# A change to a kernel

A Trainium2 kernel in Tile for eight cores. Each change is traced through the code before it is run; then its result is given, and at the end why.

## The inputs

From the reference program:

~~~python
D_MODEL = 1024
BATCH = 1
SEQ = 1024
DEPTH = 1
N_META = 16
CHUNK = 64
GDN_HEADS = 8
GDN_DK = 128
GDN_DV = 128
GDN_CONV = 4
RET_HEADS = 4
RET_DK = 256
RET_DV = 256
D_FF = 2816
FFN_CONV = 3
ROPE_BASE = 10000.0
EPS = 1e-6
GDN_QK = GDN_HEADS * GDN_DK
GDN_V = GDN_HEADS * GDN_DV
RET_QK = RET_HEADS * RET_DK
RET_V = RET_HEADS * RET_DV
IN_WIDTHS = (GDN_QK, GDN_QK, GDN_V, GDN_V, GDN_HEADS, GDN_HEADS,
             RET_QK, RET_QK, RET_V, RET_V, D_MODEL, D_MODEL)
D_IN = sum(IN_WIDTHS)
SPLIT_IDX = tuple(int(i) for i in np.cumsum(IN_WIDTHS)[:-1])
kernel_name = 'hybrid_gdn_retention_convffn_meta'
_drawn_inputs = setup_float32
def setup_float32(seed: int = 0) -> dict:
    key = jax.random.key(0)
    ks = jax.random.split(key, 16)
    f32 = jnp.float32
    nrm = lambda k, shape, s: jax.random.normal(k, shape, f32) * s
    dt = jnp.exp(jax.random.uniform(ks[6], (DEPTH, GDN_HEADS), f32, math.log(1e-3), math.log(1e-1)))
    return {
        'x': nrm(ks[0], (BATCH, SEQ, D_MODEL), 1.0),
        'meta': nrm(ks[1], (N_META, D_MODEL), 1.0),
        'norm1': 1.0 + nrm(ks[2], (DEPTH, D_MODEL), 0.02),
        'w_in': nrm(ks[3], (DEPTH, D_MODEL, D_IN), D_MODEL ** -0.5),
        'gdn_conv_w': nrm(ks[4], (DEPTH, GDN_CONV, 2 * GDN_QK + GDN_V), GDN_CONV ** -0.5),
        'gdn_a_log': jnp.log(jax.random.uniform(ks[5], (DEPTH, GDN_HEADS), f32, 1.0, 16.0)),
        'gdn_dt_bias': dt + jnp.log(-jnp.expm1(-dt)),
        'gdn_norm': 1.0 + nrm(ks[7], (DEPTH, GDN_DV), 0.02),
        'w_out': nrm(ks[8], (DEPTH, D_MODEL, D_MODEL), D_MODEL ** -0.5),
        'norm2': 1.0 + nrm(ks[9], (DEPTH, D_MODEL), 0.02),
        'w_ffn_up': nrm(ks[10], (DEPTH, D_MODEL, 2 * D_FF), D_MODEL ** -0.5),
        'ffn_conv_w': nrm(ks[11], (DEPTH, FFN_CONV, 2 * D_FF), FFN_CONV ** -0.5),
        'ffn_conv_b': nrm(ks[12], (DEPTH, 2 * D_FF), 0.02),
        'w_ffn_down': nrm(ks[13], (DEPTH, D_FF, D_MODEL), D_FF ** -0.5),
        'norm_f': 1.0 + nrm(ks[14], (D_MODEL,), 0.02),
    }
def setup_float32(seed=0):
    import zlib
    import numpy as np
    out = dict(_drawn_inputs(seed))
    spreads = {}
    factors = {'norm1': 3.116, 'gdn_norm': 8.0, 'norm2': 10.973, 'ffn_conv_b': 22.117, 'norm_f': 23.601}
    for name, (base, spread) in spreads.items():
        noise = np.random.default_rng([zlib.crc32(name.encode()), seed]).standard_normal(out[name].shape)
        drawn = base * np.exp(spread * noise) if base else spread * noise
        out[name] = __import__('jax').numpy.asarray(drawn.astype(out[name].dtype))
    for name, factor in factors.items():
        out[name] = (out[name] * factor).astype(out[name].dtype)
    return out
def setup_inputs():
    return {k: jnp.asarray(v).astype(jnp.bfloat16) for k, v in setup_float32(0).items()}
~~~

## The kernel

This version passes the check below. Parts that the changes do not touch are left out, as marked.

~~~python
import ml_dtypes
import numpy as np
import concourse.bass as bass
from concourse import mybir
from concourse.kernels.custom_comms.mesh import (
    tile_mesh_alltoall_device,
)
from concourse.replica_groups import (
    CoreAddress,
    get_dma_mask_from_physical,
    logical_to_physical_core_id,
)
BF = mybir.dt.bfloat16
F32 = mybir.dt.float32
AF = mybir.ActivationFunctionType
AL = mybir.AluOpType
AX = mybir.AxisListType
NPBF = ml_dtypes.bfloat16
NM = 16
L = 1040
HALF = 528
D = 1024
KT = 8
FF = 2816
NFF = 22
EPS = 1e-6
# ... lines 27 to 41 left out
def chunk(n):
    return (0, NM) if n == 0 else (NM + 128 * (n - 1), 128)
def make_tables():
# ... lines 45 to 50 left out
    cb = np.stack([np.asarray(m, np.float32) for m in consts], 1).astype(NPBF)
# ... lines 52 to 54 left out
    rope = np.stack([np.cos(ang), np.sin(ang)], 1).astype(NPBF)
    pc = np.zeros((8, 128, 32), np.float64)
    mini = np.zeros((8, NM, NM), np.float32)
    for core in range(8):
        r, hf = core // 2, core % 2
        lg = np.log(1.0 - 2.0 ** (-5.0 - r))
        for n in range(5):
            c0, cn = chunk(n)
# ... lines 63 to 71 left out
        ss, cc = q[:, None], q[None, :]
        mini[core] = (ss <= cc) if hf == 0 else -1.0 * (ss > cc)
    return cb, rope, pc.astype(np.float32), mini.astype(NPBF)
def kernel(tc, ins, outs):
    nc = tc.nc
    V, S, G, T = nc.vector, nc.scalar, nc.gpsimd, nc.tensor
# ... lines 78 to 80 left out
    rope_d = nc.inline_tensor(rope_np, name="rope_tab")
    pc_d = nc.inline_tensor(pc_np, name="pc_tab")
    mini_d = nc.inline_tensor(mini_np, name="mini_tab")
    pid = nc.partition_id()
    hf = pid % 2
    rh = pid // 2
    q4 = pid // 4
    x2 = ins["x"][0]
    wi = ins["w_in"][0].rearrange("(k p) c -> p k c", p=128)
    from contextlib import ExitStack
    es = ExitStack()
    with es:
        ps = es.enter_context(tc.tile_pool(name="ps", bufs=2, space=bass.MemoryType.PSUM))
        cst = es.enter_context(tc.tile_pool(name="cst", bufs=1))
        big = es.enter_context(tc.tile_pool(name="big", bufs=1))
        mh = cst.tile([128, 5], F32, name="mh")
        V.memset(mh[:], -0.5)
# ... lines 98 to 113 stand in the diff
        mask2 = cb[:, 4:6, :]
        m1 = cb[:, 6:8, :]
        lmask = cb[:, 8:14, :]
        pc = cst.tile([128, 32], F32, name="pc")
        mini = cst.tile([NM, NM], BF, name="mini")
        eps = cst.tile([128, 1], F32, name="eps")
        V.memset(eps[:], EPS)
# ... lines 121 to 124 left out
        nfb = cst.tile([128, 1024], BF, name="nfb")
        colA = cst.tile([128, 28], F32, name="colA")
        n1, n2, cw = colA[:, 0:8], colA[:, 8:16], colA[:, 16:28]
        stB = cst.tile([88, 2, 128], BF, name="stB")
        fcol = cst.tile([128, 4, 44], F32, name="fcol")
        hnT = big.tile([128, KT, L], BF, name="hnT", tag="H")
# ... lines 131 to 138 left out
        def load_ff(pool, i, gate=None):
# ... lines 140 to 145 left out
            for h_ in range(2):
                c0 = h_ * FF + i * 256
# ... lines 148 to 153 left out
        with mx:
            m = mx.enter_context(tc.tile_pool(name="mx", bufs=1))
            wk = mx.enter_context(tc.tile_pool(name="wk", bufs=2))
            wk1 = mx.enter_context(tc.tile_pool(name="wk1", bufs=1))
            w2p = mx.enter_context(tc.tile_pool(name="w2p", bufs=5))
            sx = ExitStack()
            xp = sx.enter_context(tc.tile_pool(name="xp", bufs=9))
            xq = sx.enter_context(tc.tile_pool(name="xq", bufs=2))
# ... lines 162 to 165 left out
            def load_x(i):
                t = xp.tile([128, D], BF, name="xt", tag="xt")
                if i == 0:
                    nc.sync.dma_start(out=t[0:NM, :], in_=ins["meta"][:, :])
                else:
                    nc.sync.dma_start(out=t[:], in_=x2[128 * (i - 1):128 * i, :])
                return t
# ... lines 173 to 181 stand in the diff
                pt = pb([128, KT, 128], "pt", "pr")
                for k in range(KT):
                    T.transpose(pt[:, k, 0:cn], xs[0:cn, k * 128:(k + 1) * 128], ident[0:cn, 0:cn])
                V.tensor_tensor(hnT[:, :, c0:c0 + cn], pt[:, :, 0:cn], n1.unsqueeze(2).to_broadcast([128, KT, cn]), AL.mult)
            offs = [0, 1024, 2048, 3072, 8208]
            LD = nc.sync.dma_start
            LD(out=cb[:, 0:1, :], in_=cb_d[:, 0:1, :])
# ... lines 189 to 198 stand in the diff
            LD(out=pc[:], in_=pc_d[bass.ds(pid, 1), :, :].rearrange("a p c -> p (a c)"))
            LD(out=hd8[:, 0, :], in_=ins["gdn_a_log"][0].partition_broadcast(128))
            LD(out=hd8[:, 1, :], in_=ins["gdn_dt_bias"][0].partition_broadcast(128))
            LD(out=wqkv[0], in_=wi[:, :, bass.ds(pid * 128 + offs[0], 128)])
            LD(out=wqkv[1], in_=wi[:, :, bass.ds(pid * 128 + offs[1], 128)])
            LD(out=cb[:, 1:6, :], in_=cb_d[:, 1:6, :])
            LD(out=wqkv[2], in_=wi[:, :, bass.ds(pid * 128 + offs[2], 128)])
            LD(out=gnb[:], in_=ins["gdn_norm"][0].partition_broadcast(128))
            LD(out=mini[:], in_=mini_d[bass.ds(pid, 1), :, :].rearrange("a p c -> p (a c)"))
            LD(out=cb[:, 6:14, :], in_=cb_d[:, 6:14, :])
            psA = pb([128, 16], "psA", "pr")
            T.transpose(psA[:], stA[:], ident[0:16, 0:16])
            V.tensor_copy(colA[:, 0:16], psA[:])
            gz = m.tile([128, 9, 256], BF, name="gz", tag="Tz")
# ... lines 213 to 215 left out
            for n in range(9):
                norm_tile(n, xts[n])
                if n == 2:
                    diag = m.tile([128, 12, 128], BF, name="diag", tag="Td")
                    psC = pb([128, 12], "psC", "pr")
                    T.transpose(psC[:], stC[:], ident[0:12, 0:12])
                    V.tensor_copy(cw, psC[:])
# ... lines 223 to 229 stand in the diff
                last_gate = S.activation(gz[0:cn, n, 128:256], pg[0:cn, 128:256], AF.Tanh, scale=0.5)
                V.tensor_copy(gab[0:cn, n, :, :], pg[0:cn, 256:272].rearrange("p (a b) -> p a b", a=2))
            oh = pc[:, 15:23]
            V.tensor_tensor(gab[:], gab[:], oh.unsqueeze(1).unsqueeze(1).to_broadcast([128, 9, 2, 8]), AL.mult)
            zz = m.tile([128, 9, 2], F32, name="zz")
            V.tensor_reduce(zz[:], gab[:], AX.X, AL.add)
            hsel = m.tile([128, 2, 8], F32, name="hsel")
            V.tensor_tensor(hsel[:], hd8[:], oh.unsqueeze(1).to_broadcast([128, 2, 8]), AL.mult)
            hs = m.tile([128, 2], F32, name="hs")
            V.tensor_reduce(hs[:], hsel[:], AX.X, AL.add)
            z = m.tile([128, 2, 9], F32, name="z")
            V.tensor_scalar(z[:, 0, :], zz[:, :, 0], hs[:, 1:2], None, AL.add)
# ... lines 242 to 247 left out
            tb = table("natural_log_exp_and_others", last_gate)
# ... lines 249 to 251 left out
            S.activation(az2[:], az[:, 0:18].rearrange("p (a b) -> p a b", a=2), AF.Ln, bias=1.0)
            sp = m.tile([128, 2, 9], F32, name="sp")
            V.scalar_tensor_tensor(sp[:], z[:], 0.0, az2[:], AL.max, AL.add)
            lgt = m.tile([128, 9], F32, name="lgt")
            V.tensor_scalar(lgt[:], sp[:, 0, :], ea, -1.0, AL.mult, AL.mult)
            V.memset(lgt[0:128, 0:1], 0.0)
            V.tensor_scalar(lgt[0:NM, 0:1], sp[0:NM, 0, 0:1], az[0:NM, 18:19], -1.0, AL.mult, AL.mult)
            lh = m.tile([128, 2, 9], BF, name="lh")
            V.tensor_copy(lh[:, 0, :], lgt[:])
            V.tensor_tensor(lh[:, 1, :], lgt[:], lh[:, 0, :], AL.subtract)
            lhf = m.tile([128, 2, 9], F32, name="lhf")
            V.tensor_copy(lhf[:], lh[:])
            pcol = pf([128, 3, 9], "pcol", "pr")
            for i, lt in enumerate((tri, strl, ones)):
                for e in range(2):
# ... lines 267 to 272 stand in the diff
            for e in range(2):
                for n in range(9):
                    V.tensor_scalar(LT[:, e, n, :], tri, lhf[:, e, n:n + 1], None, AL.mult)
            ga = m.tile([128, 9, 128], BF, name="ga")
            G.tensor_scalar(ga[:], gz[:, :, 128:256], 0.5, 0.5, AL.mult, AL.add)
# ... lines 278 to 355 stand in the diff
            ptx = pb([128, KT, 128], "ptx", "pr")
            pth = pb([128, KT, 2], "pth", "pr")
            for k in range(KT):
                T.transpose(ptx[:, k, :], xr[:, k * 128:(k + 1) * 128], ident)
                T.transpose(pth[:, k, :], xhs[:, k * 128:(k + 1) * 128], ident[0:2, 0:2])
            V.tensor_copy(xT[:, :, 2:130], ptx[:])
# ... lines 362 to 450 stand in the diff
                V.tensor_copy(St[:, n + 1, :], pst[:])
            sendA = m.tile([128, 8, 130], BF, name="sendA", tag="Td")
            sendB = m.tile([128, 8, 2, 130], BF, name="sendB", tag="Tq")
            for grp in GRPS:
                n0, ng = grp[0], len(grp)
# ... lines 456 to 462 stand in the diff
                    if n > 0:
                        T.matmul(po[C, i, :], lhsT=AQ[:, n, 0, :], rhs=St[:, n, :], start=False, stop=True, skip_group_check=True)
                for i, n in enumerate(grp):
                    jk = wk.tile([128, 128], BF, name="jk", tag="jk")
                    S.activation(jk[C, :], po[C, i, :], AF.Square, accum_out=so[C, 0, i:i + 1])
                V.tensor_tensor(so[C, 1, 0:ng], so[C, 0, 0:ng], fq2[C, gs], AL.mult)
# ... lines 469 to 475 stand in the diff
                if n0 > 0:
                    S.copy(sendA[:, n0 - 1:n0 - 1 + ng, 2:130], pty[:, 0:ng, :])
                nh = min(ng, 8 - n0)
                V.tensor_copy(sendA[:, n0:n0 + nh, 0:2], pty[:, 0:nh, cn - 2:cn])
# ... lines 480 to 486 stand in the diff
                return w
            rqk = rr.tile([128, 2, 2, HALF], BF, name="rqk")
            for j, o in enumerate((4112, 5136)):
                w = load_r(o)
                raw = wk1.tile([128, 2, HALF], BF, name="raw", tag="raw", bufs=2)
                for b in range(2):
                    for g0 in (0, 264):
                        pr = pf([128, 512], "pr", "pp")
                        for k in range(KT):
                            T.matmul(pr[:, 0:264], lhsT=w[:, k, b * 128:(b + 1) * 128], rhs=hh(k, g0, 264), start=(k == 0), stop=(k == KT - 1))
                        S.copy(raw[:, b, g0:g0 + 264], pr[:, 0:264])
                t1 = wk1.tile([128, 2, HALF], BF, name="t1", tag="t1", bufs=2)
                t2 = wk1.tile([128, 2, HALF], BF, name="t2", tag="t2")
                V.tensor_tensor(t1[:], raw[:], rope[:, 0, :].unsqueeze(1).to_broadcast([128, 2, HALF]), AL.mult)
                V.tensor_tensor(t2[:], raw[:], rope[:, 1, :].unsqueeze(1).to_broadcast([128, 2, HALF]), AL.mult)
                V.tensor_tensor(rqk[:, j, 0, :], t1[:, 0, :], t2[:, 1, :], AL.subtract)
                V.tensor_tensor(rqk[:, j, 1, :], t1[:, 1, :], t2[:, 0, :], AL.add)
            wv = load_r(6160)
            vp = rr.tile([128, 5, 256], BF, name="vp")
            vf = rr.tile([NM, 256], BF, name="vf")
            for n in range(5):
                c0, cn = chunk(n)
                pr = pf([128, 256], "prv", "pp")
                for k in range(KT):
                    T.matmul(pr[0:cn, :], lhsT=hh(k, c0, cn), rhs=wv[:, k, :], start=(k == 0), stop=(k == KT - 1))
                S.mul(vp[0:cn, n, :], pr[0:cn, :], pc[0:cn, n:n + 1])
            V.tensor_scalar(vf[:], vp[0:NM, 0, :], pc[0:NM, 25:26], None, AL.mult)
# ... lines 514 to 520 stand in the diff
            scT = rr.tile([128, 5, 128], BF, name="scT")
# ... lines 522 to 533 stand in the diff
                vv = vf[:] if n == 0 else vp[:, n, :]
                for b in range(2):
                    T.matmul(psr[:, b * 256:(b + 1) * 256], lhsT=kr[C, n, b * 128:(b + 1) * 128], rhs=vv, start=(n == 0 and b == 0), stop=(n == 4 and b == 1), skip_group_check=True)
                S.copy(Sr[:, n, :], psr[:])
            sall = big.tile([128, 512], BF, name="sall")
            V.memset(sall[:], 0.0)
            with tc.collective(replica_groups=GROUPS, shared_outs=[sall[:]], sems=1, stream="state") as cc:
                for arm in tc.SwitchCoreId([mybir.EngineType.Pool], n=256):
                    me = arm.logical % 8
                    if me % 2 == 0:
                        pa, mask = peer(arm, me + 1)
                        cc.remote_dma(sall[:], Sr[:, 4, :], remote_sem=cc.sems[0], pid=pa.pnc, routing_id=pa.rid, dma_engine_mask=mask)
# ... lines 546 to 549 left out
            V.tensor_scalar(spr[:], sall[:], pc[:, 23:24], None, AL.mult)
            osb = rr.tile([128, 5, 256], F32, name="osb")
            sor = rr.tile([128, 3, 5], F32, name="sor")
            V.memset(sor[:, 0, :], 0.0)
            for grp in ([0], [1, 2], [3, 4]):
# ... lines 555 to 561 stand in the diff
                    T.matmul(po, lhsT=scT[C, n, C], rhs=vp[C, n, :], start=(i == 0), stop=False, skip_group_check=True)
                    if n > 0:
                        for b in range(2):
                            T.matmul(po, lhsT=rqk[:, 0, b, c0:c0 + cn], rhs=Sr[:, n - 1, b * 256:(b + 1) * 256], start=False, stop=False, skip_group_check=True)
                    for b in range(2):
                        T.matmul(po, lhsT=rqk[:, 0, b, c0:c0 + cn], rhs=spr[:, b * 256:(b + 1) * 256], start=False, stop=(b == 1), skip_group_check=True)
                S.copy(osb[C, n0:n0 + ng, :], por[C, 0:ng, :])
                for i, n in enumerate(grp):
                    jk = wk.tile([128, 256], BF, name="jkr", tag="jkr")
                    S.activation(jk[C, :], osb[C, n, :], AF.Square, accum_out=sor[C, 0, n:n + 1])
            V.tensor_tensor(sor[:, 1, :], sor[:, 0, :], pc[:, 10:15], AL.mult)
            G.tensor_scalar(sor[:, 2, :], sor[:, 1, :], EPS, 1.0, AL.add, AL.mult)
            G.tensor_tensor(sor[:, 2, :], sor[:, 2, :], mh[:, 0:5], AL.pow)
            V.tensor_tensor(sor[:, 2, :], sor[:, 2, :], pc[:, 5:10], AL.mult)
            wgr = load_r(7184)
            wgb = load_r(9232)
            for grp in ([0, 1, 2], [3, 4]):
                pty = pb([128, 3, 2, 128], "ptyb", "pr")
                for i, n in enumerate(grp):
# ... lines 581 to 594 stand in the diff
                for hh_ in range(2):
                    d0 = 4 * hh_
                    if grp[0] == 0:
                        (S.copy if hh_ else V.tensor_copy)(sendB[:, d0:d0 + 2, :, 2:130], pty[:, 1:3, :, :])
                        V.tensor_copy(sendB[:, d0, :, 0:2], pty[:, 0, :, NM - 2:NM])
                        V.tensor_copy(sendB[:, d0 + 1:d0 + 3, :, 0:2], pty[:, 1:3, :, 126:128])
                    else:
                        last_send = (S.copy if hh_ else V.tensor_copy)(sendB[:, d0 + 2:d0 + 4, :, 2:130], pty[:, 0:2, :, :])
                        V.tensor_copy(sendB[:, d0 + 3, :, 0:2], pty[:, 0, :, 126:128])
            wo = big.tile([128, KT, D], BF, name="wo", tag="H")
            for k in range(KT):
                nc.sync.dma_start(out=wo[:, k, :], in_=ins["w_out"][0].rearrange("(k p) c -> p k c", p=128)[:, k, :])
# ... lines 607 to 615 stand in the diff
            V.tensor_copy(fcol[:].rearrange("p a b -> p (a b)"), pfc[:].rearrange("p a b -> p (a b)"))
            tile_mesh_alltoall_device(tc, recvA[:], sendA[:], "R p S f -> S p R f", replica_groups=GROUPS)
            tile_mesh_alltoall_device(tc, recvB[:], sendB[:].rearrange("p a b c -> p a (b c)"), "R p S f -> S p R f", replica_groups=GROUPS)
        fx = es.enter_context(tc.tile_pool(name="fx", bufs=1, reuse_waits="tile"))
        fw = es.enter_context(tc.tile_pool(name="fw", bufs=3, reuse_waits="tile"))
        yT = fx.tile([128, KT, 130], BF, name="yT")
        V.tensor_tensor(yT[:].rearrange("p (r e) c -> p r e c", e=2), recvA[:].rearrange("p (r e) c -> p r e c", e=2), recvB[:].rearrange("p (r h) f -> p r h f", h=2)[:, :, bass.ds(q4, 1), :].rearrange("p r a (e c) -> p r (a e) c", e=2), AL.add)
        for i in range(NPRE, NPAIR):
            load_ff(fx, i, recvB[0:1, 0, 0:1])
        warm = pf([128, 512], "warm")
        for i in range(16):
            T.matmul(warm[:], lhsT=ident, rhs=sendB[:].rearrange("p a b c -> p (a b c)")[:, 0:512], start=True, stop=True)
# ... lines 628 to 631 left out
        for b0, bn in ((0, 3), (3, 3), (6, 2)):
            pw = pf([128, 3, 130], "pwo", "pp")
# ... lines 634 to 640 left out
        for k in range(KT):
            T.matmul(pss2[:], lhsT=ones, rhs=sq2[:, k, :], start=(k == 0), stop=(k == KT - 1))
        rst = fx.tile([128, 130], F32, name="rst")
        tb = table("natural_log_exp_and_others", last_send)
        order(S.activation(rst[:], pss2[:], AF.Ln, bias=eps[:], scale=1.0 / D), tb)
        rsb = fx.tile([128, 130], F32, name="rsb")
        table("silu_and_others", S.activation(rsb[:], rst[:], AF.Exp, scale=-0.5))
        V.tensor_tensor(h2n[:], h2[:], n2.unsqueeze(2).to_broadcast([128, KT, 130]), AL.mult)
        for k in range(0, KT, 2):
            V.tensor_tensor(hn2[:, k:k + 2, :], h2n[:, k:k + 2, :], rsb[:].unsqueeze(1).to_broadcast([128, 2, 130]), AL.mult)
        pd0 = pf([128, 512], "pd0", "pr")
        pd1 = pf([128, 512], "pd1", "pr")
        pdn = (pd0, pd1)
        for k in range(KT):
            T.matmul(pdn[k // 4][:, (k % 4) * 128:(k % 4 + 1) * 128], lhsT=h2[:, k, 2:130], rhs=ident, start=(k % 4 == 0), stop=False, skip_group_check=True)
        for i in range(NFF):
# ... lines 657 to 663 stand in the diff
                S.activation(t[:], pu[:, 2:130], AF.Identity, bias=fcol[:, 3, blk:blk + 1], scale=fcol[:, 2, blk:blk + 1])
                V.scalar_tensor_tensor(t[:], pu[:, 1:129], fcol[:, 1, blk:blk + 1], t[:], AL.mult, AL.add)
                o_ = fw.tile([128, 128], BF, name="fo", tag=f"fo{h_}")
                V.scalar_tensor_tensor(o_[:], pu[:, 0:128], fcol[:, 0, blk:blk + 1], t[:], AL.mult, AL.add)
                uv.append(o_)
            sa = fw.tile([128, 128], BF, name="sa", tag="sa")
            S.activation(sa[:], uv[0][:], AF.Silu)
            gg = fw.tile([128, 128], BF, name="gg", tag="gg")
            G.tensor_tensor(gg[:], sa[:], uv[1][:], AL.mult)
            for c in range(2):
                T.matmul(pdn[c][:], lhsT=gg[:], rhs=ffw[i][1][:, c * 512:(c + 1) * 512], start=False, stop=(i == NFF - 1), skip_group_check=True)
# ... lines 675 to 689 left out
        with tc.collective(replica_groups=GROUPS, shared_outs=[allo[:]], sems=2, stream="final") as cc:
            for arm in tc.SwitchCoreId([mybir.EngineType.Pool], n=256):
                me = arm.logical % 8
                if me > 0:
                    pa, mask = peer(arm, 0)
                    for c in range(2):
                        cc.remote_dma(allo[:, c, me, :], fin[:, c * 512:(c + 1) * 512], remote_sem=cc.sems[c], pid=pa.pnc, routing_id=pa.rid, dma_engine_mask=mask)
# ... lines 697 to 702 left out
~~~

## The check

Each version is built for the chip and then run in the instruction-level simulator with its race detector on. The run must end, and the outputs must be finite and agree with the reference within bounds. A version can fail by a data race, a semaphore race, a deadlock, NaN or inf, wrong values, a read of memory that it has not written, or a refusal by the build. The simulator fills memory that was never written with NaN and refuses most reads of bytes that still belong to an earlier tile. Tile gives a tile its slot at its first write; tiles of one tag take their slots in the order in which the code first writes them, while other ready work may be reordered; a deadlock over slots is found when the kernel is built.

## Change 1, to the kernel above

~~~diff
--- before.py
+++ after.py
@@ -98,16 +98,16 @@
         def rsqrt_eps(o, i_):
             G.tensor_scalar(o, i_, EPS, 1.0, AL.add, AL.mult)
             G.tensor_tensor(o, o, mh[0:o.shape[0], 0:o.shape[1]], AL.pow)
-        NB = {"pp": 2, "pc": 4, "pr": 2}
+        NB = {"pp": 2, "ca": 2, "cb": 2, "pr": 2}
         def table(name, after):
             p = S.preload_act_table_set(name)
             order(p, after)
             return p
         def order(later, earlier):
             tc.add_manual_dep(later.ins, earlier.ins.name, mybir.DependencyInfo(mybir.DependencyClass.NoSync, mybir.DependencyReason.DATA), reason="table order")
-        def pf(shape, nm, tag="pc"):
+        def pf(shape, nm, tag="ca"):
             return ps.tile(shape, F32, name=nm, tag=tag, bufs=NB[tag])
-        def pb(shape, nm, tag="pc"):
+        def pb(shape, nm, tag="ca"):
             return ps.tile(shape, BF, name=nm, tag=tag, bufs=NB[tag])
         cb = cst.tile([128, 14, 128], BF, name="cb")
         ident, tri, strl, ones = (cb[:, i, :] for i in range(4))
@@ -173,9 +173,9 @@
             def norm_tile(i, t):
                 c0, cn = chunk(i)
                 sq = xp.tile([128, D], BF, name="sq", tag="sq", bufs=1)
-                ms = xq.tile([128, 1], F32, name="ms", tag="ms")
+                ms = xq.tile([128, 1], F32, name="ms", tag="ms", bufs=4)
                 S.activation(sq[0:cn, :], t[0:cn, :], AF.Square, scale=1.0 / 32.0, accum_out=ms[0:cn, :])
-                rs = xq.tile([128, 1], F32, name="rs", tag="rs")
+                rs = xq.tile([128, 1], F32, name="rs", tag="rs", bufs=4)
                 rsqrt_eps(rs[0:cn, :], ms[0:cn, :])
                 xs = xq.tile([128, D], BF, name="xs", tag="xs")
                 V.tensor_scalar(xs[0:cn, :], t[0:cn, :], rs[0:cn, :], None, AL.mult)
@@ -189,10 +189,10 @@
             xts = [load_x(0), load_x(1)]
             LD(out=stA[0:8, :], in_=ins["norm1"][0].rearrange("(k p) -> k p", p=128))
             LD(out=stA[8:16, :], in_=ins["norm2"][0].rearrange("(k p) -> k p", p=128))
-            xts += [load_x(2), load_x(3)]
             for j, o in enumerate(offs[3:5]):
                 LD(out=wgt[:, :, j * 128:(j + 1) * 128], in_=wi[:, :, bass.ds(pid * 128 + o, 128)])
             LD(out=wgt[:, :, 256:272], in_=wi[:, :, 4096:4112])
+            xts += [load_x(2), load_x(3)]
             for j in range(3):
                 LD(out=stC[4 * j:4 * j + 4, :], in_=ins["gdn_conv_w"][0][:, bass.ds(pid * 128 + 1024 * j, 128)])
             xts += [load_x(i) for i in range(4, 9)]
@@ -223,7 +223,7 @@
                     for j in range(12):
                         V.tensor_scalar(diag[:, j, :], ident, cw[:, j:j + 1], None, AL.mult)
                 c0, cn = chunk(n)
-                pg = pf([128, 512], "pg", "pc")
+                pg = pf([128, 512], "pg", "ca" if n % 2 else "cb")
                 for k in range(KT):
                     T.matmul(pg[0:cn, 0:272], lhsT=hnT[:, k, c0:c0 + cn], rhs=wgt[:, k, :], start=(k == 0), stop=(k == KT - 1))
                 S.activation(gz[0:cn, n, 0:128], pg[0:cn, 0:128], AF.Silu)
@@ -267,6 +267,8 @@
                     T.matmul(pcol[:, i, :], lhsT=lt, rhs=lh[:, e, :], start=(i == 0 and e == 0), stop=(e == 1), skip_group_check=True)
             ecol = m.tile([128, 3, 9], F32, name="ecol")
             S.activation(ecol[:], pcol[:], AF.Exp)
+            beta = m.tile([128, 9], F32, name="beta")
+            exps = [S.activation(beta[:], sp[:, 1, :], AF.Exp, scale=-1.0)]
             neg = m.tile([128, 9], F32, name="neg")
             V.tensor_scalar(neg[:], ecol[:, 0, :], -1.0, None, AL.mult)
             LT = m.tile([128, 2, 9, 128], BF, name="LT", tag="T4")
@@ -278,78 +280,80 @@
             G.tensor_tensor(ga[:], ga[:], gz[:, :, 0:128], AL.mult)
             G.tensor_tensor(ga[:], ga[:], gnb[:].unsqueeze(1).to_broadcast([128, 9, 128]), AL.mult)
             PA = m.tile([128, 9, 3, 128], BF, name="PA")
+            V.memset(PA[:, 0, :, :], 0.0)
             UL = m.tile([128, 9, 128], BF, name="UL")
-            YX = m.tile([128, 9, 2, 128], BF, name="YX")
-            Zt = m.tile([128, 9, 2, 128], BF, name="Zt", tag="Tz")
-            AQa = m.tile([128, 9, 2, 128], BF, name="AQa")
-            St = m.tile([128, 9, 128], BF, name="St", tag="Te")
-            GRPS = ([0], [1, 2, 3, 4], [5, 6, 7, 8])
-            E2s = []
+            Yt = m.tile([128, 9, 128], BF, name="Yt")
+            Xt = m.tile([128, 9, 128], BF, name="Xt")
+            Zt = m.tile([128, 9, 2, 128], BF, name="Zt")
+            AQa = m.tile([128, 9, 2, 128], BF, name="AQa", tag="Tz")
+            E2 = m.tile([128, 9, 2, 128], BF, name="E2", tag="TE2")
             er = m.tile([128, 9, 128], BF, name="er", tag="Te")
-            for grp in GRPS:
+            for grp in ([0], [1, 2, 3, 4], [5, 6, 7, 8]):
                 n0, ng = grp[0], len(grp)
                 cn = chunk(n0)[1]
                 C = slice(0, cn)
                 gs = slice(n0, n0 + ng)
-                c0 = chunk(n0)[0]
-                pd = pf([128, 4, 128], "pd")
+                pd = pf([128, 4, 128], "pd", "ca")
                 for e in range(2):
                     T.matmul(pd[C, 0:ng, C], lhsT=strl[:, C], rhs=LT[:, e, gs, C], start=(e == 0), stop=(e == 1))
                 E = wk.tile([128, 4, 128], BF, name="E", tag="E")
-                S.activation(E[C, 0:ng, C], pd[C, 0:ng, C], AF.Exp)
-                pe = pf([128, 4, 128], "pe")
+                exps.append(S.activation(E[C, 0:ng, C], pd[C, 0:ng, C], AF.Exp))
+                pe = pf([128, 4, 128], "pe", "cb")
                 for e in range(2):
                     T.matmul(pe[:, 0:ng, C], lhsT=ones, rhs=LT[:, e, gs, C], start=(e == 0), stop=(e == 1))
-                S.activation(er[:, gs, C], pe[:, 0:ng, C], AF.Exp)
-                for n in grp:
-                    V.tensor_scalar(AQa[:, n, 1, :], ident, ecol[:, 2, n:n + 1], None, AL.mult)
-                E2 = wk1.tile([128, 4, 2, 128], BF, name="E2", tag="E2", bufs=3)
-                V.tensor_tensor(E2[C, 0:ng, :, C], E[C, 0:ng, C].unsqueeze(2).to_broadcast([cn, ng, 2, cn]), mask2[C, :, C].unsqueeze(1).to_broadcast([cn, ng, 2, cn]), AL.mult)
-                E2s.append(E2)
+                exps.append(S.activation(er[:, gs, C], pe[:, 0:ng, C], AF.Exp))
+                V.tensor_tensor(E2[C, gs, :, C], E[C, 0:ng, C].unsqueeze(2).to_broadcast([cn, ng, 2, cn]), mask2[C, :, C].unsqueeze(1).to_broadcast([cn, ng, 2, cn]), AL.mult)
+            tb = table("silu_and_others", exps[0])
+            for e_ in exps[1:]:
+                order(tb, e_)
             u = m.tile([128, 3, 3 + L], BF, name="u", tag="T1")
             V.memset(u[:, :, 0:3], 0.0)
             qkv = m.tile([128, 3, L], BF, name="qkv", tag="Tq")
+            ss = m.tile([128, 2, 9], F32, name="ss")
+            rn = m.tile([128, 2, 9], F32, name="rn")
+            fq = m.tile([128, 9], F32, name="fq")
+            fq2 = m.tile([128, 9], F32, name="fq2")
+            nk = m.tile([128, 9], F32, name="nk")
+            sc = m.tile([128, 9], F32, name="sc")
+            kds = m.tile([128, 9], F32, name="kds")
             GR = [(0, 400), (400, 384), (784, 256)]
-            for gi, (g0, gn) in enumerate(GR):
+            TG = ([0, 1, 2, 3], [4, 5, 6], [7, 8])
+            CT = ("ca", "cb", "ca")
+            for (g0, gn), grp in zip(GR, TG):
+                n0, ng = grp[0], len(grp)
+                gs = slice(n0, n0 + ng)
                 for j in range(3):
                     pq = pf([128, 512], "pq", "pp")
                     for k in range(KT):
                         T.matmul(pq[:, 0:gn], lhsT=wqkv[j][:, k, :], rhs=hnT[:, k, g0:g0 + gn], start=(k == 0), stop=(k == KT - 1))
                     (V.tensor_copy if j != 1 else S.copy)(u[:, j, 3 + g0:3 + g0 + gn], pq[:, 0:gn])
-                for j in range(3):
-                    pcv = pf([128, 512], "pcv", "pp")
+                for j in (1, 0, 2):
+                    pcv = pf([128, 512], "pcv", "pr")
                     for a in range(4):
                         T.matmul(pcv[:, 0:gn], lhsT=diag[:, 4 * j + a, :], rhs=u[:, j, g0 + a:g0 + a + gn], start=(a == 0), stop=(a == 3))
-                    last_silu = S.activation(qkv[:, j, g0:g0 + gn], pcv[:, 0:gn], AF.Silu)
-            sqk = m.tile([128, 2, L], BF, name="sqk", tag="T3")
-            V.tensor_tensor(sqk[:], qkv[:, 0:2, :], qkv[:, 0:2, :], AL.mult)
-            pss = pf([128, 2, 9], "pss", "pr")
-            V.memset(pss[:], 1.0)
-            for n in range(9):
-                c0, cn = chunk(n)
-                for j in range(2):
-                    T.matmul(pss[0:cn, j, n:n + 1], lhsT=sqk[:, j, c0:c0 + cn], rhs=ones[:, 0:1], start=True, stop=True, skip_group_check=True)
-            lqk = m.tile([128, 2, 9], F32, name="lqk")
-            tb = table("natural_log_exp_and_others", last_silu)
-            order(S.activation(lqk[:], pss[:], AF.Ln, bias=eps[:]), tb)
-            fq = m.tile([128, 9], F32, name="fq")
-            S.activation(fq[:], lqk[:, 0, :], AF.Exp, scale=-0.5)
-            V.tensor_scalar(fq[:], fq[:], 128.0 ** -0.5, None, AL.mult)
-            fq2 = m.tile([128, 9], F32, name="fq2")
-            V.scalar_tensor_tensor(fq2[:], fq[:], 1.0 / 128.0, fq[:], AL.mult, AL.mult)
-            nk = m.tile([128, 9], F32, name="nk")
-            S.activation(nk[:], lqk[:, 1, :], AF.Exp, scale=0.5)
-            sc = m.tile([128, 9], F32, name="sc")
-            V.tensor_tensor(sc[:], lqk[:, 1, :], sp[:, 1, :], AL.add)
-            S.activation(sc[:], sc[:], AF.Exp, scale=-1.0)
-            kds = m.tile([128, 9], F32, name="kds")
-            V.tensor_tensor(kds[:], sc[:], ecol[:, 1, :], AL.mult)
+                    order(S.activation(qkv[:, j, g0:g0 + gn], pcv[:, 0:gn], AF.Silu), tb)
+                sqk = wk1.tile([128, 2, 400], BF, name="sqk", tag="raw", bufs=2)
+                V.tensor_tensor(sqk[:, :, 0:gn], qkv[:, 0:2, g0:g0 + gn], qkv[:, 0:2, g0:g0 + gn], AL.mult)
+                pss = pf([128, 2, 4], "pss", "pr")
+                V.memset(pss[:], 1.0)
+                for i, n in enumerate(grp):
+                    c0, cn = chunk(n)
+                    for j in range(2):
+                        T.matmul(pss[0:cn, j, i:i + 1], lhsT=sqk[:, j, c0 - g0:c0 - g0 + cn], rhs=ones[:, 0:1], start=True, stop=True, skip_group_check=True)
+                V.tensor_scalar(ss[:, :, gs], pss[:, :, 0:ng], EPS, None, AL.add)
+                G.tensor_tensor(rn[:, :, gs], ss[:, :, gs], mh[:, 0:1].unsqueeze(1).to_broadcast([128, 2, ng]), AL.pow)
+                V.tensor_tensor(sc[:, gs], rn[:, 1, gs], rn[:, 1, gs], AL.mult)
+                V.tensor_tensor(sc[:, gs], sc[:, gs], beta[:, gs], AL.mult)
+                V.tensor_tensor(nk[:, gs], rn[:, 1, gs], ss[:, 1, gs], AL.mult)
+                V.tensor_tensor(kds[:, gs], sc[:, gs], ecol[:, 1, gs], AL.mult)
+                V.tensor_scalar(fq[:, gs], rn[:, 0, gs], 128.0 ** -0.5, None, AL.mult)
+                V.scalar_tensor_tensor(fq2[:, gs], fq[:, gs], 1.0 / 128.0, fq[:, gs], AL.mult, AL.mult)
             xr = xp.tile([128, D], BF, name="xr", tag="xt")
             nc.sync.dma_start(out=xr[:], in_=x2[bass.ds(pid * 128, 128), :])
             xh0 = xp.tile([2, D], BF, name="xh0", tag="xt")
             xh1 = xp.tile([2, D], BF, name="xh1", tag="xt")
-            nc.scalar.dma_start(out=xh0[:], in_=ins["meta"][14:16, :])
-            nc.scalar.dma_start(out=xh1[:], in_=x2.rearrange("(j t) d -> j t d", t=128)[bass.ds((pid + 7) % 8, 1), 126:128, :].rearrange("a t d -> (a t) d"))
+            nc.sync.dma_start(out=xh0[:], in_=ins["meta"][14:16, :])
+            nc.sync.dma_start(out=xh1[:], in_=x2.rearrange("(j t) d -> j t d", t=128)[bass.ds((pid + 7) % 8, 1), 126:128, :].rearrange("a t d -> (a t) d"))
             xhs = xp.tile([2, D], BF, name="xhs", tag="xt")
             V.tensor_tensor(xhs[:], xh0[:], xh1[:], AL.subtract)
             V.scalar_tensor_tensor(xhs[:], xhs[:], pc[0:2, 24:25], xh1[:], AL.mult, AL.add)
@@ -362,89 +366,86 @@
             V.tensor_copy(xT[:, :, 0:2], pth[:])
             sx.close()
             rr = mx.enter_context(tc.tile_pool(name="rr", bufs=1, reuse_waits="tile"))
-            for grp in GRPS:
+            Rr = m.tile([128, 9, 2, 128], BF, name="Rr")
+            AQ = m.tile([128, 9, 2, 128], BF, name="AQ", tag="T4")
+            St = m.tile([128, 9, 128], BF, name="St", tag="Te")
+            for gi, grp in enumerate(TG):
+                ct = CT[gi]
                 n0, ng = grp[0], len(grp)
-                c0, cn = chunk(n0)
                 gs = slice(n0, n0 + ng)
-                V.tensor_tensor(AQa[:, gs, 0, 0:cn], qkv[:, 0, c0:c0 + cn * ng].rearrange("p (n c) -> p n c", n=ng), er[:, gs, 0:cn], AL.mult)
-            Rr = m.tile([128, 9, 2, 128], BF, name="Rr", tag="T3")
-            AQ = m.tile([128, 9, 2, 128], BF, name="AQ", tag="T4")
-            for grp, E2 in zip(GRPS, E2s):
-                n0, ng = grp[0], len(grp)
-                cn = chunk(n0)[1]
-                C = slice(0, cn)
-                gs = slice(n0, n0 + ng)
-                c0 = chunk(n0)[0]
-                ptk = pb([128, 4, 2, 128], "ptk")
+                for p0 in range(n0, n0 + ng, 2):
+                    pk = pf([128, 2, 2, 128], "pk", ct)
+                    for i, n in enumerate(range(p0, min(p0 + 2, n0 + ng))):
+                        a0, cn = chunk(n)
+                        C = slice(0, cn)
+                        T.matmul(pk[C, i, 0, C], lhsT=qkv[:, 1, a0:a0 + cn], rhs=qkv[:, 1, a0:a0 + cn], start=True, stop=True, skip_group_check=True)
+                        T.matmul(pk[C, i, 1, C], lhsT=qkv[:, 1, a0:a0 + cn], rhs=qkv[:, 0, a0:a0 + cn], start=True, stop=True, skip_group_check=True)
+                        V.scalar_tensor_tensor(PA[C, n, 0:2, C], pk[C, i, :, C], sc[C, n:n + 1], E2[C, n, :, C], AL.mult, AL.mult)
+                ptu = pb([128, 4, 128], "ptu", ct)
                 for i, n in enumerate(grp):
-                    a0 = chunk(n)[0]
+                    T.transpose(ptu[:, i, :], PA[:, n, 0, :], ident)
+                S.copy(UL[:, gs, :], ptu[:, 0:ng, :])
+                idb = ident.unsqueeze(1).to_broadcast([128, ng, 128])
+                V.tensor_tensor(Yt[:, gs, :], PA[:, gs, 0, :], m1[:, 0, :].unsqueeze(1).to_broadcast([128, ng, 128]), AL.mult)
+                V.tensor_tensor(Yt[:, gs, :], idb, Yt[:, gs, :], AL.subtract)
+                V.tensor_tensor(Xt[:, gs, :], UL[:, gs, :], m1[:, 1, :].unsqueeze(1).to_broadcast([128, ng, 128]), AL.mult)
+                V.tensor_tensor(Xt[:, gs, :], idb, Xt[:, gs, :], AL.subtract)
+                for lv in range(6):
+                    b = 2 << lv
+                    def cols(t, par):
+                        return t.rearrange("p n (g two b) -> p n g two b", two=2, b=b)[:, :, :, par, :]
+                    def colv(t, par):
+                        return t.rearrange("p (g two b) -> p g two b", two=2, b=b)[:, :, par, :]
+                    Lm = wk1.tile([128, 4, 128], BF, name="Lm", tag="Lm", bufs=4)
+                    G.tensor_tensor(Lm[:, 0:ng, :], UL[:, gs, :], lmask[:, lv, :].unsqueeze(1).to_broadcast([128, ng, 128]), AL.mult)
+                    pw = pf([128, 4, 128], "pw", ct)
+                    for i, n in enumerate(grp):
+                        T.matmul(pw[:, i, :], lhsT=Lm[:, i, :], rhs=Yt[:, n, :], start=(i == 0), stop=True, skip_group_check=True)
+                    W = wk.tile([128, 4, 128], BF, name="W", tag="W", bufs=3)
+                    S.copy(W[:, 0:ng, :], pw[:, 0:ng, :])
+                    pz = pf([128, 2, 4, 64], "pz", ct)
+                    for i, n in enumerate(grp):
+                        T.matmul(pz[:, 0, i, :], lhsT=Xt[:, n, :], rhs=colv(W[:, i, :], 1), start=(i == 0), stop=True, skip_group_check=True)
+                    for i, n in enumerate(grp):
+                        if lv < 5:
+                            T.matmul(pz[:, 1, i, :], lhsT=W[:, i, :], rhs=colv(Xt[:, n, :], 0), start=False, stop=True, skip_group_check=True)
+                    for j, t in enumerate((Yt, Xt)):
+                        if j == 0 or lv < 5:
+                            yv = cols(t[:, gs, :], 1 - j)
+                            V.tensor_tensor(yv, yv, pz[:, j, 0:ng, :].rearrange("p n (g b) -> p n g b", b=b), AL.subtract)
+            for gi, grp in enumerate(TG):
+                (g0, gn) = GR[gi]
+                for n in grp:
+                    a0, cn = chunk(n)
+                    C = slice(0, cn)
+                    V.tensor_tensor(AQa[:, n, 0, C], qkv[:, 0, a0:a0 + cn], er[:, n, C], AL.mult)
+                    V.tensor_scalar(AQa[:, n, 1, :], ident, ecol[:, 2, n:n + 1], None, AL.mult)
+                    ptk = pb([128, 2, 128], "ptk", "pr")
                     for j in range(2):
-                        T.transpose(ptk[C, i, j, :], qkv[:, 1 + j, a0:a0 + cn], ident)
-                for i, n in enumerate(grp):
-                    S.mul(Rr[C, n, 0, :], ptk[C, i, 1, :], nk[C, n:n + 1])
-                    V.tensor_scalar(Rr[C, n, 1, :], ptk[C, i, 0, :], neg[C, n:n + 1], None, AL.mult)
-                    S.mul(PA[C, n, 2, :], ptk[C, i, 0, :], kds[C, n:n + 1])
-                for i, n in enumerate(grp):
-                    a0 = chunk(n)[0]
-                    pk = pf([128, 2, 128], "pk")
-                    T.matmul(pk[C, 0, C], lhsT=qkv[:, 1, a0:a0 + cn], rhs=qkv[:, 1, a0:a0 + cn], start=True, stop=False, skip_group_check=True)
-                    T.matmul(pk[C, 1, C], lhsT=qkv[:, 1, a0:a0 + cn], rhs=qkv[:, 0, a0:a0 + cn], start=False, stop=True, skip_group_check=True)
-                    V.scalar_tensor_tensor(PA[C, n, 0:2, C], pk[C, :, C], sc[C, n:n + 1], E2[C, i, :, C], AL.mult, AL.mult)
-                ptu = pb([128, 4, 128], "ptu")
-                for i, n in enumerate(grp):
-                    T.transpose(ptu[C, i, C], PA[C, n, 0, C], ident[C, C])
-                S.copy(UL[C, gs, C], ptu[C, 0:ng, C])
-                for n in grp:
-                    V.tensor_tensor(YX[C, n, 0, C], PA[C, n, 0, C], m1[C, 0, C], AL.mult)
-                    V.tensor_tensor(YX[C, n, 1, C], UL[C, n, C], m1[C, 1, C], AL.mult)
-                V.tensor_tensor(YX[C, gs, :, C], ident[C, C].unsqueeze(1).unsqueeze(1).to_broadcast([cn, ng, 2, cn]), YX[C, gs, :, C], AL.subtract)
-            for lv in range(6):
-                Lm = m.tile([128, 9, 128], BF, name="Lm", tag="Lm", bufs=2)
-                for grp in GRPS:
-                    n0, ng = grp[0], len(grp)
-                    cn = chunk(n0)[1]
-                    C = slice(0, cn)
-                    gs = slice(n0, n0 + ng)
-                    nl = 3 if cn == NM else 6
-                    if lv >= nl:
-                        continue
-                    G.tensor_tensor(Lm[C, gs, C], UL[C, gs, C], lmask[C, lv, C].unsqueeze(1).to_broadcast([cn, ng, cn]), AL.mult)
-                    pw = pf([128, 4, 128], "pw")
-                    for i, n in enumerate(grp):
-                        T.matmul(pw[C, i, C], lhsT=Lm[C, n, C], rhs=YX[C, n, 0, C], start=True, stop=True, skip_group_check=True)
-                    W = wk.tile([128, 4, 128], BF, name="W", tag="W")
-                    S.copy(W[C, 0:ng, C], pw[C, 0:ng, C])
-                    nj = 1 if lv == nl - 1 else 2
-                    b = 2 << lv
-                    hc = cn // 2
-                    def cols(t, par):
-                        return t.rearrange("p (g two b) -> p g two b", two=2, b=b)[:, :, par, :]
-                    pz = pf([128, 4, 2, 64], "pz")
-                    for i, n in enumerate(grp):
-                        T.matmul(pz[C, i, 0, 0:hc], lhsT=YX[C, n, 1, C], rhs=cols(W[C, i, C], 1), start=True, stop=True, skip_group_check=True)
-                        if nj == 2:
-                            T.matmul(pz[C, i, 1, 0:hc], lhsT=W[C, i, C], rhs=cols(YX[C, n, 1, C], 0), start=True, stop=True, skip_group_check=True)
-                    for j in range(nj):
-                        yv = YX[C, gs, j, C].rearrange("p n (g two b) -> p n g two b", two=2, b=b)[:, :, :, 1 - j, :]
-                        V.tensor_tensor(yv, yv, pz[C, 0:ng, j, 0:hc].rearrange("p n (g b) -> p n g b", b=b), AL.subtract)
-            for pr_ in ([0], [1, 2], [3, 4], [5, 6], [7, 8]):
+                        T.transpose(ptk[C, j, :], qkv[:, 1 + j, a0:a0 + cn], ident)
+                    S.mul(Rr[C, n, 0, :], ptk[C, 1, :], nk[C, n:n + 1])
+                    V.tensor_scalar(Rr[C, n, 1, :], ptk[C, 0, :], neg[C, n:n + 1], None, AL.mult)
+                    S.mul(PA[C, n, 2, :], ptk[C, 0, :], kds[C, n:n + 1])
+            GRPS = ([0], [1, 2, 3], [4, 5, 6], [7, 8])
+            for pr_ in ([0], [1, 2], [3], [4, 5], [6], [7, 8]):
                 n0, ng = pr_[0], len(pr_)
                 cn = chunk(n0)[1]
                 C = slice(0, cn)
                 gs = slice(n0, n0 + ng)
-                pzz = pf([128, 2, 2, 128], "pzz")
+                ct = "cb" if 4 <= n0 <= 6 else "ca"
+                pzz = pf([128, 2, 2, 128], "pzz", ct)
                 for i, n in enumerate(pr_):
-                    T.matmul(pzz[C, i, :, :], lhsT=YX[C, n, 0, C], rhs=Rr[C, n, :, :], start=(i == 0), stop=True, skip_group_check=True)
+                    T.matmul(pzz[C, i, :, :], lhsT=Yt[C, n, C], rhs=Rr[C, n, :, :], start=(i == 0), stop=True, skip_group_check=True)
                 S.copy(Zt[C, gs, :, :], pzz[C, 0:ng, :, :])
                 if n0 > 0:
-                    pa = pf([128, 2, 2, 128], "pa")
+                    pa = pf([128, 2, 2, 128], "pa", ct)
                     for i, n in enumerate(pr_):
                         T.matmul(pa[:, i, :, :], lhsT=Zt[:, n, 1, :], rhs=PA[:, n, 1:3, :], start=(i == 0), stop=True, skip_group_check=True)
-                    V.tensor_tensor(AQ[:, gs, :, :], pa[:], AQa[:, gs, :, :], AL.add)
+                    V.tensor_tensor(AQ[:, gs, :, :], pa[:, 0:ng, :, :], AQa[:, gs, :, :], AL.add)
             for n in range(8):
                 cn = chunk(n)[1]
                 C = slice(0, cn)
-                pst = pf([128, 128], "pst")
+                pst = pf([128, 128], "pst", "pr")
                 T.matmul(pst[:], lhsT=PA[C, n, 2, :], rhs=Zt[C, n, 0, :], start=True, stop=(n == 0))
                 if n > 0:
                     T.matmul(pst[:], lhsT=AQ[:, n, 1, :], rhs=St[:, n, :], start=False, stop=True)
@@ -456,7 +457,8 @@
                 cn = chunk(n0)[1]
                 C = slice(0, cn)
                 gs = slice(n0, n0 + ng)
-                po = pf([128, 4, 128], "po")
+                ct = "cb" if 4 <= n0 <= 6 else "ca"
+                po = pf([128, 4, 128], "po", ct)
                 so = wk.tile([128, 3, 4], F32, name="so", tag="so")
                 for i, n in enumerate(grp):
                     T.matmul(po[C, i, :], lhsT=PA[C, n, 1, C], rhs=Zt[C, n, 0, :], start=(i == 0), stop=(n == 0), skip_group_check=True)
@@ -469,7 +471,7 @@
                 rsqrt_eps(so[C, 2, 0:ng], so[C, 1, 0:ng])
                 V.tensor_tensor(so[C, 2, 0:ng], so[C, 2, 0:ng], fq[C, gs], AL.mult)
                 ya = wk.tile([128, 4, 128], BF, name="ya", tag="E")
-                pty = pb([128, 4, 128], "pty")
+                pty = pb([128, 4, 128], "pty", ct)
                 for i, n in enumerate(grp):
                     V.scalar_tensor_tensor(ya[C, i, :], po[C, i, :], so[C, 2, i:i + 1], ga[C, n, :], AL.mult, AL.mult)
                     T.transpose(pty[:, i, C], ya[C, i, :], ident[C, C])
@@ -480,7 +482,7 @@
             def hh(k, g0, gn):
                 return hnT[:, k, bass.ds(hf * 512 + g0, gn)]
             rope = rr.tile([128, 2, HALF], BF, name="rope")
-            nc.scalar.dma_start(out=rope[:], in_=rope_d[:, :, bass.ds(hf * 512, HALF)])
+            nc.sync.dma_start(out=rope[:], in_=rope_d[:, :, bass.ds(hf * 512, HALF)])
             def load_r(o):
                 w = w2p.tile([128, KT, 256], BF, name="wr", tag="wr")
                 nc.sync.dma_start(out=w[:], in_=wi[:, :, bass.ds(rh * 256 + o, 256)])
@@ -514,7 +516,7 @@
             kr = rr.tile([128, 5, 256], BF, name="kr")
             for n in range(5):
                 c0, cn = chunk(n)
-                ptr = pb([128, 256], "ptr", "pr")
+                ptr = pb([128, 256], "ptr", "pp")
                 for b in range(2):
                     T.transpose(ptr[0:cn, b * 128:(b + 1) * 128], rqk[:, 1, b, c0:c0 + cn], ident)
                 S.copy(kr[0:cn, n, :], ptr[0:cn, :])
@@ -522,12 +524,12 @@
             for n in range(5):
                 c0, cn = chunk(n)
                 C = slice(0, cn)
-                psc = pf([128, 128], "psc", "pr")
+                psc = pf([128, 128], "psc", "pp")
                 for b in range(2):
                     T.matmul(psc[C, C], lhsT=rqk[:, 1, b, c0:c0 + cn], rhs=rqk[:, 0, b, c0:c0 + cn], start=(b == 0), stop=(b == 1))
                 V.tensor_tensor(scT[C, n, C], psc[C, C], mini[:] if n == 0 else tri, AL.mult)
             Sr = rr.tile([128, 5, 512], BF, name="Sr")
-            psr = pf([128, 512], "psr", "pr")
+            psr = pf([128, 512], "psr", "pp")
             for n in range(5):
                 cn = chunk(n)[1]
                 C = slice(0, cn)
@@ -555,7 +557,7 @@
                 n0, ng = grp[0], len(grp)
                 cn = chunk(n0)[1]
                 C = slice(0, cn)
-                por = pf([128, 2, 256], "por", "pr")
+                por = pf([128, 2, 256], "por", "pp")
                 for i, n in enumerate(grp):
                     c0 = chunk(n)[0]
                     po = por[C, i, :]
@@ -581,14 +583,14 @@
                     c0, cn = chunk(n)
                     C = slice(0, cn)
                     prg = pf([128, 2, 256], "prg", "pp")
-                    gr = wk1.tile([128, 512], BF, name="gr", tag="E2", bufs=3)
+                    gr = wk1.tile([128, 512], BF, name="gr", tag="gr", bufs=2)
                     for j, w in enumerate((wgr, wgb)):
                         for k in range(KT):
                             T.matmul(prg[C, j, :], lhsT=hh(k, c0, cn), rhs=w[:, k, :], start=(j == 0 and k == 0), stop=(k == KT - 1), skip_group_check=True)
                     S.activation(gr[C, 0:256], prg[C, 0, :], AF.Silu)
                     S.activation(gr[C, 256:512], prg[C, 1, :], AF.Tanh, scale=0.5)
                     V.scalar_tensor_tensor(gr[C, 0:256], gr[C, 256:512], 1.0, gr[C, 0:256], AL.add, AL.mult)
-                    yb = wk.tile([128, 256], BF, name="yb", tag="W")
+                    yb = wk.tile([128, 256], BF, name="yb", tag="W", bufs=3)
                     V.scalar_tensor_tensor(yb[C, :], osb[C, n, :], sor[C, 2, n:n + 1], gr[C, 0:256], AL.mult, AL.mult)
                     for b in range(2):
                         T.transpose(pty[:, i, b, C], yb[C, b * 128:(b + 1) * 128], ident[C, C])
@@ -607,9 +609,9 @@
             for i in range(NPRE):
                 load_ff(pre, i)
             for tp in range(3):
-                nc.scalar.dma_start(out=stB[44 * (tp % 2):44 * (tp % 2) + 44, tp // 2, :], in_=ins["ffn_conv_w"][0][tp].rearrange("(k p) -> k p", p=128))
-            nc.scalar.dma_start(out=stB[44:88, 1, :], in_=ins["ffn_conv_b"][0].rearrange("(k p) -> k p", p=128))
-            nc.scalar.dma_start(out=nfb[:], in_=ins["norm_f"][:].partition_broadcast(128))
+                nc.sync.dma_start(out=stB[44 * (tp % 2):44 * (tp % 2) + 44, tp // 2, :], in_=ins["ffn_conv_w"][0][tp].rearrange("(k p) -> k p", p=128))
+            nc.sync.dma_start(out=stB[44:88, 1, :], in_=ins["ffn_conv_b"][0].rearrange("(k p) -> k p", p=128))
+            nc.sync.dma_start(out=nfb[:], in_=ins["norm_f"][:].partition_broadcast(128))
             pfc = pb([128, 2, 88], "pfc", "pr")
             for i in range(2):
                 T.transpose(pfc[:, i, :], stB[:, i, :], ident[0:88, 0:88])
@@ -657,7 +659,7 @@
             uv = []
             for h_ in range(2):
                 blk = i + NFF * h_
-                pu = pf([128, 130], "pu")
+                pu = pf([128, 130], "pu", "cb" if h_ else "ca")
                 for k in range(KT):
                     T.matmul(pu[:], lhsT=ffw[i][0][:, k, h_, :], rhs=hn2[:, k, :], start=(k == 0), stop=(k == KT - 1))
                 t = fw.tile([128, 128], F32, name="ft", tag=f"ft{h_}")
~~~

### Trace

1. The hunks, in order.
- PSUM tag `pc` (4 slots) becomes `ca` and `cb` (2 each). The default tag is `ca`.
- `ms` and `rs` get bufs=4.
- The loads of x tiles 2 and 3 move behind `wgt`.
- `pg` alternates `cb`/`ca`.
- New `beta` and list `exps`.
- `PA[:, 0]` is zeroed. `YX` splits into `Yt` and `Xt`. `Zt` gets its own slot and `AQa` takes `Tz`. `E2` becomes one tile, tag `TE2`.
- The conv loop computes norms per group through `ss`, `rn` and a Pool `pow`. `pcv` moves to `pr`. A Silu table preload follows `exps`.
- Several DMAs move from the ACT queue to SP.
- The inverse runs per group of `TG` at full 128 rows. `ptk` and `pst` use `pr`; `pzz`, `pa`, `po` and `pty` use `ca`/`cb`.
- `GRPS` becomes [0],[1,2,3],[4,5,6],[7,8].
- `ptr`, `psc`, `psr` and `por` move to `pp`. `gr` gets its own tag. `W` and `yb` get bufs=3. `pu` uses `ca`/`cb`.

2. Bank count: pp 2 + ca 2 + cb 2 + pr 2 = 8, which is all eight. Largest tiles: `pk`, `pzz`, `pa` [2,2,128] fp32 = 2048 B; `pz` [2,4,64] fp32 = 2048 B; `po` 2048 B. Each fits one bank. A left-out line that still names "pc" would fail on the dictionary; no printed line does.

3. Do the slots of one PSUM tag close a cycle?
- `ca` in group 0: `pk` (n=0,1), `pk` (2,3), `ptu`, then `pw`, `pz` six times. `pw` is freed by `S.copy(W...)`, which needs no later `ca` tile; `pz` is freed by the subtractions.
- Group 1 runs on `cb`, group 2 on `ca` again.
- `pzz` is freed by the copy to `Zt`, before `pa` is needed.
- `po` lives until `ya`, and `pty` is needed beside it: two tiles, two slots.
- `pr` per conv group: three `pcv`, one `pss`. Each has its own reader. Then `ptx` and `pth` (two slots, both freed by copies), nine `ptk`, eight `pst`. The `pst` chain waits on `St`, written from the previous `pst`, which is already filled.
- `pp`: `psr` is held across its five steps, but `kr`, `vp` and `vf` are written by earlier `pp` tiles. `por` comes after `psr`.
- `pd0` and `pd1` hold both `pr` slots in the FFN, where `pu` uses `ca`/`cb`.
No tile waits on a later tile of its own tag.

4. SBUF tags with one slot. `Te`: `er` then `St`. All readers of `er` (`AQa[:, n, 0, C]`) come in the code before the first `St` write, in the `pst` loop. `T4`: `LT` then `AQ`; `LT` is last read by `pe`. `Tz`: `gz` then `AQa`; `gz` is last read by the `ga` multiplication on Pool. `Tq`: `qkv` then `sendB`, with `qkv` last read by `ptk`. `raw`: three `sqk` of 1600 B, then `raw` of 2112 B, bufs=2 in both calls. None closes a cycle.

5. Space per partition: E2 6144 → 4608, and `gr` adds 2048; `Lm` 4608 → 4096; `W` +1024; `AQa`/`Zt`, `YX`/`Yt`+`Xt` and T3/`Rr` balance. Growth is about 1 KiB plus small columns. The total cannot be formed.

6. Groups of the conv. Chunks 0–3 are 16+3·128 = 400 columns, 4–6 are 400..784, 7–8 are 784..1040; these match `GR`. For the middle group `c0 - g0` is 0, 128, 256 with gn = 384. `pcv` reads `u` up to g0+3+gn−1, the last column just written; the three columns before g0+3 come from the previous group or the zeros.

7. `pss`: memset to 1.0, then single-column matmuls with start=True. The Trainium skill's PSUM page states that `first_mm` clears bits and not data, so earlier columns and the ones below row 16 of chunk 0 remain. `ss` thus has every element finite and positive. The Pool `pow` reads only SBUF (`ss`, `mh`), legal since GpSimd has no PSUM access. `mh[:, 0:1]` as [128,1,1] broadcasts to [128,2,ng].

8. Values. Old `sc` = exp(−(ln s + sp)) = (1/s)·exp(−sp). New: rn²·beta with `beta` = exp(−sp[:,1]). Equal. `nk` = rn·s = √s, as before. `fq` = rn·128^−0.5, as before. `kds` = sc·ecol, as before.

9. Activation tables. `tb` is ordered after `beta` and every `E` and `er`, and each conv Silu after `tb`. Is `ecol`'s Exp left outside? It is not in `exps`. It needs `pcol`, fed from `lh`; the `E` inputs `pd` need `LT`, from `lhf`, a copy of the same `lh`, on later TensorE instructions. It precedes `E` in the code and is ready sooner. Should it nevertheless slip behind `tb`, the skill's ScalarE page has the back end put a load before every activation that needs one. Wrong values do not follow from the printed lines.

10. Does chunk 0 at 128 rows read unwritten bytes? `T.transpose(ptu[:, i, :], PA[:, n, 0, :], ident)` reads all of `PA[:, 0, 0]`. `V.memset(PA[:, 0, :, :], 0.0)` wrote it, and the product then fills 16×16. `UL[:, gs, :]` is written whole, so `Yt` and `Xt` start as identity outside 16×16. For lv 3..5 the masked `UL` of chunk 0 has nothing outside 16 rows; should a mask touch the inner block, does it add a wrong term? A level-lv block pairs halves of width b = 16 or more, and chunk 0 lies wholly in the first half, so those products are zero. Closed.

11. `pw` and `pz` accumulate flags. In `pz` the first matmul has start=True and clears the bank's bits; the rest use start=False on disjoint columns, so they overwrite. Could another go first? All operands of one group are whole-group writes (`W`, `Yt`, `Xt`), and Tile keeps matmuls into one bank of one tile in code order. At lv = 5 the j=1 half is neither written nor read. With b=2, `cols` gives [128, ng, 32, 2], and `pz[:, j, 0:ng, :]` splits to the same shape; at b=64 it is [128, ng, 1, 64]. Both fit.

12. `pk`: two start=True matmuls per chunk, each complete alone; the second leaves the first's data. The read for chunk 0 is `pk[C, i, :, C]`, just what was written. The write of chunk 1 into the bank VectorE is reading is serialised by the same-bank tracking.

13. The state part. `pzz` for [3] and [6] has ng=1, and `pa[:, 0:ng]` follows. Every chunk 1..8 of `AQ` is written: [1,2],[3],[4,5],[6],[7,8]. `St[:, 0]` and `AQ[:, 0]` are unwritten and used only under `if n > 0`. `Zt[:, n, 1, :]` is read only for n>0. `pa` has one PSUM input beside SBUF `AQa`.

14. `sendA`: columns 2:130 get 0..2, 3..5, 6..7. Halo: n0=0 → 0; n0=1 → 1..3; n0=4 → 4..6; n0=7 → min(2,1)=1 → 7. All eight are covered.

15. DMAs moved to SP: plain, non-casting, legal there. `wo` waits for `hnT`'s readers; no reader of `hnT` needs `wo`, `stB` or `nfb`. `xr`, `xh0` and `xh1` take freed `xt` slots of nine. `last_silu` and `lqk` have no printed reader left; the names `E2s` and `YX` are gone as well.

16. Weighing: no printed line gives a fault. The riskiest new access is the full-height read of `PA[:, 0, 0, :]`, closed by the memset of `PA[:, 0]`; next is the unlisted `ecol` Exp, closed by its earlier readiness. What stays open is the unseen SBUF total and left-out PSUM calls. The forecast is a pass.

Verdict before the run: it passes the check (chance of passing: 83 in 100).

### Result

The version passed the check.

## Why change 1 passed

A near version read memory that it had not written, or went out of bounds:

~~~text
concourse.bass_interp.WorkerFailure: Worker process crashed during simulation: 1 (exit code 1), 2 (exit code 1), 3 (exit code 1), 4 (exit code 1), 5 (exit code 1), 6 (exit code 1), 7 (exit code 1), 8 (exit code 1)
Worker 1 raised RuntimeError: Attempt to read data for psum tensor pk_833 (id: 51) accessed memory that's potentially conflicting with
- pd_567 (line 109, id: 24)
(The other workers' errors are in this exception's `raised`, and on stderr.)
~~~

From that version to this one:

~~~diff
--- before.py
+++ after.py
@@ -379,6 +379,6 @@
                         a0, cn = chunk(n)
                         C = slice(0, cn)
-                        T.matmul(pk[C, i, 0, C], lhsT=qkv[:, 1, a0:a0 + cn], rhs=qkv[:, 1, a0:a0 + cn], start=(i == 0), stop=False, skip_group_check=True)
-                        T.matmul(pk[C, i, 1, C], lhsT=qkv[:, 1, a0:a0 + cn], rhs=qkv[:, 0, a0:a0 + cn], start=False, stop=True, skip_group_check=True)
+                        T.matmul(pk[C, i, 0, C], lhsT=qkv[:, 1, a0:a0 + cn], rhs=qkv[:, 1, a0:a0 + cn], start=True, stop=True, skip_group_check=True)
+                        T.matmul(pk[C, i, 1, C], lhsT=qkv[:, 1, a0:a0 + cn], rhs=qkv[:, 0, a0:a0 + cn], start=True, stop=True, skip_group_check=True)
                         V.scalar_tensor_tensor(PA[C, n, 0:2, C], pk[C, i, :, C], sc[C, n:n + 1], E2[C, n, :, C], AL.mult, AL.mult)
                 ptu = pb([128, 4, 128], "ptu", ct)
~~~

The easiest place to break is `pk`, where one bank now holds two chunks. `TG[0]` starts with chunk 0 (16 rows) and chunk 1 (128 rows), so `pk[C, 0, ...]` writes 16 partitions and `pk[C, 1, ...]` writes 128.

The near version set `start=(i == 0)` on chunk 0's first matmul and `start=False` on the rest. The PSUM page states the deciding rule: `first_mm` clears bits over the bank times the 32-partition quadrants that the matmul writes, and a matmul without it adds where the bit is set. A 16-row output clears partitions 0 to 31 only. Chunk 1 would add onto partitions 32 to 127 of an earlier tile in that `ca` slot. The message names `pk_833` against `pd_567`, and `pd` uses `ca`; the message names no rows, but the pair n = 0, 1 is the only place the code leaves, since it alone mixes heights: in every other `pk` the first start clears all four quadrants.

Here every `pk` matmul has `start=True, stop=True`: a complete product that adds to nothing. Clearing the neighbour's bits is harmless because no later matmul adds there. In the kernel before the change each chunk had its own `pk`, both matmuls of one height. `pzz`, `pa` and `po` still use `start=(i == 0)`, but their groups keep [0] alone.

On a chip. No chip run of this version is shown, and a pass in the simulator leaves that open.

The trace in hindsight. The forecast was right. Step 12 decided it: "two start=True matmuls per chunk, each complete alone" is the line that keeps `pk` right. It did not compare 16 rows with 128, so the danger was closed without being seen, and step 16 named the `PA` read as riskiest instead. Step 11 likewise left out row counts; `pw` and `pz` write 128 rows for every chunk, and in step 13's tiles chunk 0 stands alone. Step 10 rested on the left-out mask table, and step 9 on a guess that `ecol`'s Exp comes early; the pass settles the values in the simulator. The open SBUF total and left-out PSUM calls of step 16 are settled by the build.

To carry over. When a change packs outputs of different row counts into one PSUM bank, check that each matmul without `start=True` has every quadrant it writes cleared by an earlier start, not just its bank.
